# PSUM placement of the per-chunk state updates in the GLA part (PE producer and DVE consumer)

A Trainium2 kernel in raw Bass, reviewed for correctness before it was run.

## The reference

~~~python
import jax, jax.numpy as jnp
from jax import lax
import numpy as np
D_MODEL = 1024
BATCH = 1
SEQ = 512
DEPTH = 2
N_EVEN = (DEPTH + 1) // 2
N_ODD = DEPTH // 2
EPS = 1e-6
D_FF = 2816
N_MEM = 256
XA_HEADS = 4
XA_HEAD_DIM = D_MODEL // XA_HEADS
A_HEADS = 8
A_HEAD_DIM = 64
A_WIDTH = A_HEADS * A_HEAD_DIM
KV_RANK = 256
IDX_HEADS = 8
IDX_DIM = 64
TOPK_MAX = 256
Q_BLOCK = 128
B_WIDTH = D_MODEL - A_WIDTH
B_BLOCKS = 8
B_BLOCK_DIM = B_WIDTH // B_BLOCKS
CONV_W = 4
LRU_C = 8.0
EVEN_SPLITS = (A_WIDTH, KV_RANK, IDX_HEADS * IDX_DIM, IDX_DIM, IDX_HEADS, B_WIDTH, B_WIDTH)
EVEN_IN = sum(EVEN_SPLITS)
GLA_HEADS = 4
GLA_DK = D_MODEL // 2
GLA_DV = D_MODEL
GLA_DKH = GLA_DK // GLA_HEADS
GLA_DVH = GLA_DV // GLA_HEADS
GLA_GATE_RANK = 16
GLA_TAU = 16.0
GLA_CHUNK = 64
ODD_SPLITS = (GLA_DK, GLA_DK, GLA_DV, GLA_GATE_RANK, GLA_DV)
ODD_IN = sum(ODD_SPLITS)
N_FFN1_PRE, N_FFN1_POST, N_MIX_PRE, N_MIX_POST, N_XA_PRE, N_XA_POST, N_MEM_NORM, N_FFN2_PRE, N_FFN2_POST = range(9)
N_NORMS = 9
kernel_name = "hybrid_dsa_rglru_gla_macaron_block"
def _split(t, sizes):
    return jnp.split(t, np.cumsum(sizes)[:-1].tolist(), axis=-1)
def rmsnorm(x, g):
    xf = x.astype(jnp.float32)
    y = xf * lax.rsqrt(jnp.mean(xf * xf, axis=-1, keepdims=True) + EPS)
    return (y * g.astype(jnp.float32)).astype(x.dtype)
def swiglu(x, w_gu, w_down):
    g, u = jnp.split(x @ w_gu, 2, axis=-1)
    return (jax.nn.silu(g) * u) @ w_down
def causal_dwconv(x, w, b):
    y = lax.conv_general_dilated(x, w[:, None, :].astype(x.dtype), window_strides=(1,),
                                 padding=[(CONV_W - 1, 0)], dimension_numbers=('NWC', 'WIO', 'NWC'),
                                 feature_group_count=x.shape[-1])
    return y + b
def rg_lru(xc, w_ra, b_ra, w_ri, b_ri, lam):
    Bb, S, _ = xc.shape
    xb = xc.reshape(Bb, S, B_BLOCKS, B_BLOCK_DIM)
    r = jax.nn.sigmoid((jnp.einsum('bsgi,gij->bsgj', xb, w_ra) + b_ra).astype(jnp.float32)).reshape(Bb, S, B_WIDTH)
    i = jax.nn.sigmoid((jnp.einsum('bsgi,gij->bsgj', xb, w_ri) + b_ri).astype(jnp.float32)).reshape(Bb, S, B_WIDTH)
    log_a = -LRU_C * r * jax.nn.softplus(-lam.astype(jnp.float32))
    a = jnp.exp(log_a)
    b = jnp.sqrt(-jnp.expm1(2.0 * log_a)) * (i * xc.astype(jnp.float32))
    def combine(left, right):
        a1, b1 = left
        a2, b2 = right
        return a1 * a2, a2 * b1 + b2
    _, h = lax.associative_scan(combine, (a, b), axis=1)
    return h.astype(xc.dtype)
def dsa_attention(q, k, v, q_idx, k_idx, w_idx):
    Bb, S = q.shape[0], q.shape[1]
    n_blk = S // Q_BLOCK
    top_k = min(TOPK_MAX, S // 4)
    key_pos = jnp.arange(S)
    def block(args):
        qb, qib, wb, start = args
        t = start + jnp.arange(Q_BLOCK)
        sc = jnp.einsum('bqhd,bsd->bqhs', qib, k_idx, preferred_element_type=jnp.float32) * (IDX_DIM ** -0.5)
        score = jnp.einsum('bqhs,bqh->bqs', jax.nn.relu(sc), wb.astype(jnp.float32) * (IDX_HEADS ** -0.5))
        causal = key_pos[None, :] <= t[:, None]
        score = jnp.where(causal[None], score, -jnp.inf)
        _, idx = lax.top_k(score, top_k)
        kg = jax.vmap(lambda kk, ii: kk[ii])(k, idx)
        vg = jax.vmap(lambda vv, ii: vv[ii])(v, idx)
        s = jnp.einsum('bqhd,bqkhd->bqhk', qb, kg, preferred_element_type=jnp.float32) * (A_HEAD_DIM ** -0.5)
        valid = (idx <= t[None, :, None])[:, :, None, :]
        p = jax.nn.softmax(jnp.where(valid, s, -jnp.inf), axis=-1)
        return jnp.einsum('bqhk,bqkhd->bqhd', p.astype(vg.dtype), vg)
    def to_blocks(a):
        return a.reshape(Bb, n_blk, Q_BLOCK, *a.shape[2:]).swapaxes(0, 1)
    starts = jnp.arange(n_blk) * Q_BLOCK
    out = lax.map(block, (to_blocks(q), to_blocks(q_idx), to_blocks(w_idx), starts))
    return out.swapaxes(0, 1).reshape(q.shape)
def even_mixer(h, w_in, kv_norm, w_uk, w_uv, conv_w, conv_b, w_ra, b_ra, w_ri, b_ri, lam, w_out):
    Bb, S, _ = h.shape
    q, c_kv, q_i, k_i, w_i, gate_b, x_b = _split(h @ w_in, EVEN_SPLITS)
    c_kv = rmsnorm(c_kv, kv_norm)
    k = (c_kv @ w_uk).reshape(Bb, S, A_HEADS, A_HEAD_DIM)
    v = (c_kv @ w_uv).reshape(Bb, S, A_HEADS, A_HEAD_DIM)
    a_out = dsa_attention(q.reshape(Bb, S, A_HEADS, A_HEAD_DIM), k, v,
                          q_i.reshape(Bb, S, IDX_HEADS, IDX_DIM), k_i, w_i).reshape(Bb, S, A_WIDTH)
    xc = causal_dwconv(x_b, conv_w, conv_b)
    b_out = rg_lru(xc, w_ra, b_ra, w_ri, b_ri, lam) * jax.nn.gelu(gate_b)
    return jnp.concatenate([a_out, b_out], axis=-1) @ w_out
def gla_mixer(h, w_in, w_g2, b_g, head_norm, w_out):
    Bb, S, _ = h.shape
    nc = S // GLA_CHUNK
    q, k, v, g_lr, r = _split(h @ w_in, ODD_SPLITS)
    gk = jax.nn.log_sigmoid((g_lr @ w_g2 + b_g).astype(jnp.float32)) / GLA_TAU
    def chunks(a, dh):
        return a.astype(jnp.float32).reshape(Bb, nc, GLA_CHUNK, GLA_HEADS, dh).transpose(0, 1, 3, 2, 4)
    q = chunks(q, GLA_DKH) * (GLA_DKH ** -0.5)
    k = chunks(k, GLA_DKH)
    v = chunks(v, GLA_DVH)
    G = jnp.cumsum(chunks(gk, GLA_DKH), axis=3)
    G_last = G[:, :, :, -1:, :]
    q_dec = q * jnp.exp(G)
    k_inv = k * jnp.exp(-G)
    k_rem = k * jnp.exp(G_last - G)
    tril = jnp.tril(jnp.ones((GLA_CHUNK, GLA_CHUNK), dtype=bool))
    att = jnp.where(tril, jnp.einsum('bnhid,bnhjd->bnhij', q_dec, k_inv), 0.0)
    o_intra = jnp.einsum('bnhij,bnhjv->bnhiv', att, v)
    def step(state, xs):
        qd, kr, vv, dec = xs
        o = jnp.einsum('bhid,bhdv->bhiv', qd, state)
        state = dec[..., None] * state + jnp.einsum('bhjd,bhjv->bhdv', kr, vv)
        return state, o
    s0 = jnp.zeros((Bb, GLA_HEADS, GLA_DKH, GLA_DVH), jnp.float32)
    xs = (q_dec.swapaxes(0, 1), k_rem.swapaxes(0, 1), v.swapaxes(0, 1), jnp.exp(G_last[:, :, :, 0, :]).swapaxes(0, 1))
    _, o_inter = lax.scan(step, s0, xs)
    o = o_intra + o_inter.swapaxes(0, 1)
    o = o.transpose(0, 1, 3, 2, 4).reshape(Bb, S, GLA_HEADS, GLA_DVH)
    o = rmsnorm(o, head_norm).reshape(Bb, S, GLA_DV).astype(h.dtype) * jax.nn.silu(r)
    return o @ w_out
def mem_cross_attention(h, mem_n, w_q, w_kv, w_o):
    Bb, S, _ = h.shape
    M = mem_n.shape[1]
    q = (h @ w_q).reshape(Bb, S, XA_HEADS, XA_HEAD_DIM)
    k, v = jnp.split(mem_n @ w_kv, 2, axis=-1)
    k = k.reshape(Bb, M, XA_HEADS, XA_HEAD_DIM)
    v = v.reshape(Bb, M, XA_HEADS, XA_HEAD_DIM)
    s = jnp.einsum('bshd,bmhd->bhsm', q, k, preferred_element_type=jnp.float32) * (XA_HEAD_DIM ** -0.5)
    p = jax.nn.softmax(s, axis=-1)
    o = jnp.einsum('bhsm,bmhd->bshd', p.astype(v.dtype), v).reshape(Bb, S, D_MODEL)
    return o @ w_o
def setup_inputs(seed: int = 0) -> dict:
    key = jax.random.key(seed)
    ks = iter(jax.random.split(key, 32))
    f32 = jnp.float32
    def nrm(shape, fan_in):
        return jax.random.normal(next(ks), shape, f32) * (fan_in ** -0.5)
    def small(shape, scale=0.01):
        return jax.random.normal(next(ks), shape, f32) * scale
    def gain(shape):
        return 1.0 + jax.random.normal(next(ks), shape, f32) * 0.02
    u = jax.random.uniform(next(ks), (N_EVEN, B_WIDTH), f32, 0.9, 0.999)
    a_base = u ** (1.0 / LRU_C)
    lam = jnp.log(a_base) - jnp.log1p(-a_base)
    return {
        "x": jax.random.normal(next(ks), (BATCH, SEQ, D_MODEL), f32),
        "mem": jax.random.normal(next(ks), (BATCH, N_MEM, D_MODEL), f32),
        "norms": gain((DEPTH, N_NORMS, D_MODEL)),
        "ffn_w_gu": nrm((DEPTH, 2, D_MODEL, 2 * D_FF), D_MODEL),
        "ffn_w_down": nrm((DEPTH, 2, D_FF, D_MODEL), D_FF),
        "xa_w_q": nrm((DEPTH, D_MODEL, D_MODEL), D_MODEL),
        "xa_w_kv": nrm((DEPTH, D_MODEL, 2 * D_MODEL), D_MODEL),
        "xa_w_o": nrm((DEPTH, D_MODEL, D_MODEL), D_MODEL),
        "ev_w_in": nrm((N_EVEN, D_MODEL, EVEN_IN), D_MODEL),
        "ev_kv_norm": gain((N_EVEN, KV_RANK)),
        "ev_w_uk": nrm((N_EVEN, KV_RANK, A_WIDTH), KV_RANK),
        "ev_w_uv": nrm((N_EVEN, KV_RANK, A_WIDTH), KV_RANK),
        "ev_conv_w": nrm((N_EVEN, CONV_W, B_WIDTH), CONV_W),
        "ev_conv_b": small((N_EVEN, B_WIDTH)),
        "ev_w_ra": nrm((N_EVEN, B_BLOCKS, B_BLOCK_DIM, B_BLOCK_DIM), B_BLOCK_DIM),
        "ev_b_ra": small((N_EVEN, B_BLOCKS, B_BLOCK_DIM)),
        "ev_w_ri": nrm((N_EVEN, B_BLOCKS, B_BLOCK_DIM, B_BLOCK_DIM), B_BLOCK_DIM),
        "ev_b_ri": small((N_EVEN, B_BLOCKS, B_BLOCK_DIM)),
        "ev_lam": lam,
        "ev_w_out": nrm((N_EVEN, D_MODEL, D_MODEL), D_MODEL),
        "od_w_in": nrm((N_ODD, D_MODEL, ODD_IN), D_MODEL),
        "od_w_g2": nrm((N_ODD, GLA_GATE_RANK, GLA_DK), GLA_GATE_RANK),
        "od_b_g": small((N_ODD, GLA_DK), 0.1),
        "od_head_norm": gain((N_ODD, GLA_DVH)),
        "od_w_out": nrm((N_ODD, GLA_DV, D_MODEL), GLA_DV),
    }
def reference(x, mem, norms, ffn_w_gu, ffn_w_down, xa_w_q, xa_w_kv, xa_w_o,
              ev_w_in, ev_kv_norm, ev_w_uk, ev_w_uv, ev_conv_w, ev_conv_b, ev_w_ra, ev_b_ra,
              ev_w_ri, ev_b_ri, ev_lam, ev_w_out,
              od_w_in, od_w_g2, od_b_g, od_head_norm, od_w_out):
    h = x
    for layer in range(DEPTH):
        g = norms[layer]
        f = swiglu(rmsnorm(h, g[N_FFN1_PRE]), ffn_w_gu[layer, 0], ffn_w_down[layer, 0])
        h = h + 0.5 * rmsnorm(f, g[N_FFN1_POST])
        hn = rmsnorm(h, g[N_MIX_PRE])
        if layer % 2 == 0:
            e = layer // 2
            m = even_mixer(hn, ev_w_in[e], ev_kv_norm[e], ev_w_uk[e], ev_w_uv[e], ev_conv_w[e], ev_conv_b[e],
                           ev_w_ra[e], ev_b_ra[e], ev_w_ri[e], ev_b_ri[e], ev_lam[e], ev_w_out[e])
        else:
            o = layer // 2
            m = gla_mixer(hn, od_w_in[o], od_w_g2[o], od_b_g[o], od_head_norm[o], od_w_out[o])
        h = h + rmsnorm(m, g[N_MIX_POST])
        mem_n = rmsnorm(mem, g[N_MEM_NORM])
        c = mem_cross_attention(rmsnorm(h, g[N_XA_PRE]), mem_n, xa_w_q[layer], xa_w_kv[layer], xa_w_o[layer])
        h = h + rmsnorm(c, g[N_XA_POST])
        f = swiglu(rmsnorm(h, g[N_FFN2_PRE]), ffn_w_gu[layer, 1], ffn_w_down[layer, 1])
        h = h + 0.5 * rmsnorm(f, g[N_FFN2_POST])
    return h
_drawn_inputs = setup_inputs
def setup_inputs(seed=0):
    import zlib
    import numpy as np
    out = dict(_drawn_inputs(seed))
    spreads = {}
    factors = {'ev_kv_norm': 4.755,
     'ev_b_ra': 193.943,
     'ev_b_ri': 64.0,
     'od_head_norm': 200.0,
     'ev_conv_b': 6.86}
    for name, (base, spread) in spreads.items():
        noise = np.random.default_rng([zlib.crc32(name.encode()), seed]).standard_normal(out[name].shape)
        drawn = base * np.exp(spread * noise) if base else spread * noise
        out[name] = __import__('jax').numpy.asarray(drawn.astype(out[name].dtype))
    for name, factor in factors.items():
        out[name] = (out[name] * factor).astype(out[name].dtype)
    return out
~~~

## The kernel before

This version failed with a data race:

~~~text
PsumBankConflict: PSUM bank conflict (core 0): PE WRITE(ps) and the earlier PE WRITE(ps) both use PSUM bank 2, partitions 0-31, and nothing orders them: the earlier instruction is PE instruction #7548 and engine PE is only synchronized with PE instructions through #7546. PSUM collision: two Tensor Engine matmuls from different row tiles (stationary operands at SBUF partitions 0 and 64, tiling mode 64x128) write the same PSUM bank quadrant (partitions 0-127 and 0-127) without ordering. The PE array runs different row tiles of one tiling mode concurrently; on trn2 this is NRT error 1004 (PSUM_COLLISION) at 4 or more fp32 columns per matmul and silently wrong sums at 1-2 columns. Order the two with a semaphore wait, or put them on different banks. (neuron-cc's scheduler fences such pairs, in a pass concourse does not run; Tile serializes the accesses to each PSUM bank.)
Prior Instruction I-10857 :  PE Matmult out=[dt.float32@ps_set+1024:[[4096, 128], [1, 256]]] in=[dt.float32@g_v_set:[[4096, 64], [1, 256]], dt.float32@g_krt_set:[[2048, 64], [1, 128]]] start_tensor_calc=True stop_tensor_calc=True tile_size=(64, 128) tile_position=(0, 0) 
Current Instruction I-10858 :  PE Matmult out=[dt.float32@ps_set+1280:[[4096, 128], [1, 256]]] in=[dt.float32@g_v_set+262144:[[4096, 64], [1, 256]], dt.float32@g_krt_set+131072:[[2048, 64], [1, 128]]] start_tensor_calc=True stop_tensor_calc=True tile_size=(64, 128) tile_position=(64, 0)  update:S[g_u_full]++1
~~~

Parts that the change does not touch are left out, as marked.

~~~python
import numpy as np
import concourse.bass as bass
from concourse import mybir
from contextlib import ExitStack
DM, SEQ, NMEM = 1024, 512, 256
DFF = 2816
P = 128
KT = DM // P
TT = SEQ // P
FT = DFF // P
MT = NMEM // P
EPS = 1e-6
UB = 8
UW = UB * P
XH, XD = 4, 256
AH, AD = 8, 64
IH, ID = 8, 64
TOPK = min(256, SEQ // 4)
RANK = 256
LRUT = 512 // P
CONV = 4
GH, GDK, GDV = 4, 128, 256
CH = 64
GR = 16
SLOTS = 4
LATE = 3
AHEAD = 4
PARTS = [("ffn", 0, 0), ("even", 0, 0), ("cross", 0, 0), ("ffn", 0, 1),
         ("ffn", 1, 0), ("gla", 1, 0), ("cross", 1, 0), ("ffn", 1, 1)]
UNITS = {
# ... lines 31 to 36 left out
COLS = {}
# ... lines 38 to 49 left out
def trunk(nc, parts, x, mem, wstream, cols, gains, post_gains, mem_gains, head_gain, w_ra, w_ri, w_g2, out):
    f32, f32r = mybir.dt.float32, mybir.dt.float32r
    ALU, ACT, AX = mybir.AluOpType, mybir.ActivationFunctionType, mybir.AxisListType
    U, _ = unit_starts(parts)
    NU = wstream.shape[0]
    NP = len(parts)
    ctx = ExitStack()
    with ctx:
        def sb(name, shape, dt=f32):
            return ctx.enter_context(nc.sbuf_tensor(name, shape, dt))
        def sem(name):
            return ctx.enter_context(nc.semaphore(name))
# ... lines 62 to 75 left out
        with ExitStack() as own:
            def part_sb(name, shape, dt=f32):
                return own.enter_context(nc.sbuf_tensor(name, shape, dt))
            act_hi = part_sb("act_hi", [P, FT, SEQ], f32r)
            act_lo = part_sb("act_lo", [P, FT, SEQ], f32r)
        with ExitStack() as own:
            w_late = own.enter_context(nc.sbuf_tensor("w_late", [P, 2 * LATE, UW], f32r))
        with ExitStack() as own:
            def part_sb(name, shape, dt=f32):
                return own.enter_context(nc.sbuf_tensor(name, shape, dt))
# ... lines 86 to 95 left out
        with ExitStack() as own:
            def part_sb(name, shape, dt=f32):
                return own.enter_context(nc.sbuf_tensor(name, shape, dt))
# ... lines 99 to 114 left out
            with ExitStack() as early:
                e_qi = early.enter_context(nc.sbuf_tensor("e_qi", [P, 4, SEQ], f32))
                e_ck = early.enter_context(nc.sbuf_tensor("e_ck", [P, 2, SEQ], f32))
                e_ck_hi = early.enter_context(nc.sbuf_tensor("e_ck_hi", [P, 2, SEQ], f32r))
                e_ck_lo = early.enter_context(nc.sbuf_tensor("e_ck_lo", [P, 2, SEQ], f32r))
                e_xb = early.enter_context(nc.sbuf_tensor("e_xb", [P, LRUT, SEQ + 4], f32))
            e_p = part_sb("e_p", [P, 3, SEQ])
            e_pT = part_sb("e_pT", [P, 2, TT, SEQ])
        with ExitStack() as own:
            def part_sb(name, shape, dt=f32):
                return own.enter_context(nc.sbuf_tensor(name, shape, dt))
            g_q = part_sb("g_q", [P, GH, SEQ])
            g_k = part_sb("g_k", [P, GH, SEQ])
            g_kr = part_sb("g_kr", [P, GH, SEQ])
            g_krt = part_sb("g_krt", [P, TT, GH, P])
            g_v = part_sb("g_v", [P, TT, DM])
            g_r = part_sb("g_r", [P, KT, SEQ])
            g_lr = part_sb("g_lr", [GR, SEQ])
            g_w2 = part_sb("g_w2", [GR, GH * GDK])
            g_t = part_sb("g_t", [P, 2, SEQ])
            g_S = part_sb("g_S", [P, GH, 3, GDV])
            g_dec = part_sb("g_dec", [P, GH, SEQ // CH])
            g_att = part_sb("g_att", [P, 2, P])
            g_mask = part_sb("g_mask", [P, P])
            g_gain = part_sb("g_gain", [P, GDV])
            g_st = part_sb("g_st", [P, 4, TT * GH])
            g_keep = part_sb("g_keep", [P, SEQ])
        ps = ctx.enter_context(nc.psum_tensor("ps", [P, 8, SEQ], f32))
# ... lines 143 to 203 left out
        OUT = []
# ... lines 205 to 234 left out
        PROJ = {"ffn": {}, "cross": {"k": KT, "q": KT},
# ... lines 236 to 247 left out
        R_FIRST, R_BLOCKS = 2, 3
        r_done = {(UB * (j + 1 - R_FIRST) - 1) // R_BLOCKS: j for j in range(R_FIRST, KT)}
        VG = {"ffn": 0, "cross": 2, "even": 1, "gla": 2}
        V0 = [sum(VG[k] for k, _, _ in parts[:i]) for i in range(NP)]
        ATI = {"ffn": 0, "cross": XH * TT, "even": AH * TT, "gla": 0}
        ATO = {"ffn": 0, "cross": XH * 2, "even": AH // 2, "gla": 0}
# ... lines 254 to 272 left out
        def three(dst, wh, wl, xh, xl, start, stop):
            nc.tensor.matmul(dst, wh, xh, start=start, stop=False)
            nc.tensor.matmul(dst, wh, xl, start=False, stop=False)
            return nc.tensor.matmul(dst, wl, xh, start=False, stop=stop)
        def unit_tile(pe, v, like, dst, xh, xl):
            pe.wait_ge(w_ready, v + 1)
# ... lines 279 to 287 left out
        NEG, NOT_CAUSAL, TAKEN = -3.0e38, -3.4e38, -3.2e38
# ... lines 289 to 375 left out
        def _(act):
# ... lines 377 to 552 left out
            def attend(i, heads, p, st, scale, slots, out_banks, nk, direct, beside=None):
                a0, o0 = A0[i], O0[i]
                N = heads * TT
# ... lines 556 to 678 left out
            def gla(i):
                nc.scalar.dma_start(g_w2[:, :], w_g2).then_inc(gs["w2_in"], 16)
                nc.scalar.dma_start(g_gain[:, :], head_gain.to_broadcast([P, GDV])).then_inc(gs["gain_in"], 16)
                act.preload_act_table_set("natural_log_exp_and_others")
                act.wait_ge(w_free, U[i, "g_lr"] + 3)
# ... lines 684 to 723 left out
                for n in range(GH):
                    act.wait_ge(gs["krT"], n + 1)
                    nc.scalar.activation(g_krt[:, :, n, :], bank(n).rearrange("p (t c) -> p t c", t=TT), ACT.Copy)\
                        .then_inc(gs["krt"], 1)
                for step in range(TT * GH + 1):
                    w = step - 1
                    if w >= 0:
                        T, n = w // GH, w % GH
                        act.wait_ge(gs["o_full"], w + 1)
                        nc.scalar.activation(f[:, T, n * GDV:(n + 1) * GDV], bank(4 + w % 2)[:, 0:GDV], ACT.Copy)
                        if w > 0:
                            act.wait_ge(gs["osq"], w)
                        nc.scalar.activation(tmp[:, 2, 0:GDV], bank(4 + w % 2)[:, 0:GDV], ACT.Square,
                                             accum_out=g_st[:, 0, w:w + 1]).then_inc(gs["osq"], 1)
                        if n == GH - 1:
                            act.wait_ge(gs["osq"], w + 1)
                            nc.scalar.activation(g_st[:, 3, GH * T:GH * (T + 1)], g_st[:, 0, GH * T:GH * (T + 1)],
                                                 ACT.Sqrt, scale=1.0 / GDV, bias=eps[:, 0:1]).then_inc(gs["root"], 1)
                    if step in r_done:
                        gate(r_done[step])
# ... lines 744 to 763 left out
        def _(dve):
# ... lines 765 to 941 left out
            def attend(i, heads, p, pT, st, scale, slots, out_banks, nk, bias, beside=None):
                a0 = A0[i]
                N = heads * TT
# ... lines 945 to 994 left out
            def even(i):
                L = lambda k: e_lam[:, k, :]
# ... lines 997 to 1064 left out
                def factor(c, k):
                    T, R = f_r[:, c, :], tmp[:, c, :]
                    if k == 0:
                        dve.wait_ge(e["tanh"], c + 1)
                        link(nc.vector.tensor_scalar(R, R, 0.5, 0.5, ALU.mult, ALU.add))
                    elif k == 1:
                        link(nc.vector.scalar_tensor_tensor(e_t[:, 0, :], T, 1.0, R, ALU.add, ALU.mult))
                    elif k == 2:
                        link(nc.vector.tensor_scalar(e_t[:, 0, :], e_t[:, 0, :], -1.0, 2.0, ALU.mult, ALU.add))
                    elif k == 3:
                        link(nc.vector.tensor_tensor(R, R, e_t[:, 0, :], ALU.mult))
                    else:
                        dve.wait_ge(e["t2"], c + 1)
                        nc.vector.tensor_scalar(f_i[:, c, :], R, 2.0, -1.0, ALU.mult, ALU.add).then_inc(e["bv"], 1)
                r = 0
                for seg, n in (("x_b", 4), ("uk", 1), ("uv", 1), ("gate", 4), ("q", 4)):
                    for q in range(n):
                        split_units(i, seg, 1, q)
                        for _ in range(4):
                            take(r)
                            r += 1
                def recurrence(step):
                    if step < 12:
                        for n in (2 * step - 4, 2 * step - 3):
                            factor(n // 5, n % 5)
                    c, k = divmod(step - 13, 5)
                    if not 0 <= c < LRUT:
                        return
                    if k == 0:
                        dve.wait_ge(e["sqrt"], c + 1)
                        link(nc.vector.tensor_tensor(e_t[:, 0, :], f_r[:, c, :], tmp[:, c, :], ALU.mult))
                    elif k == 1:
                        dve.wait_ge(e["t2"], c + 1)
                        link(nc.vector.tensor_tensor(e_t[:, 0, :], e_t[:, 0, :], e_xc[:, c, :], ALU.mult))
                    elif k == 2:
                        dve.wait_ge(e["bv"], LRUT)
                        link(nc.vector.tensor_tensor_scan(e_t[:, 1, :], f_i[:, c, :], e_t[:, 0, :], 0.0,
                                                          ALU.mult, ALU.add))
                    elif k == 3:
                        dve.wait_ge(e["gelu"], c + 1)
                        nc.vector.tensor_tensor(e_xc[:, c, :], e_t[:, 1, :], e_gate[:, c, :], ALU.mult)\
                            .then_inc(e["y"], 1)
                    else:
                        dve.wait_ge(e["y_hi"], c + 1)
                        nc.vector.tensor_tensor(x_lo[:, 4 + c, :], e_xc[:, c, :], x_hi[:, 4 + c, :].bitcast(f32),
                                                ALU.subtract).then_inc(e["y_ready"], 1)
                dve.wait_ge(e["tri"], 1)
                attend(i, AH, e_p, e_pT, e_st, AD ** -0.5, even_slots, 1, lambda t: t + 1,
                       lambda t: e_tri[:, :] if t == 0 else e_sc[:, t - 1, 0:(t + 1) * P], recurrence)
                output(i, "out", KT // 2)
            def gla(i):
                split_units(i, "g_lr", 1)
                project(i, "q", GH)
                project(i, "k", GH)
                dve.wait_ge(gs["keep"], 2)
                for n in range(GH):
                    z = g_kr[:, n, :]
                    split_units(i, "v", 1, 2 * n)
                    dve.wait_ge(gs["ln"], n + 1)
                    if n > 0:
                        dve.wait_ge(gs["e"], 2 * n)
                    link(nc.vector.scalar_tensor_tensor(tmp[:, 1, :], z, 0.0, tmp[:, 0, :], ALU.min, ALU.subtract))
                    nc.vector.tensor_tensor_scan(tmp[:, 2, :], g_keep[:, :], tmp[:, 1, :], 0.0, ALU.mult, ALU.add)\
                        .then_inc(gs["G"], 1)
                    dve.wait_ge(gs["G"], 2 * n + 1)
                    G = tmp[:, 2, :].rearrange("p (c t) -> p c t", t=CH)
                    nc.vector.tensor_tensor(tmp[:, 3, :].rearrange("p (c t) -> p c t", t=CH),
                                            G[:, :, CH - 1:CH].to_broadcast([P, SEQ // CH, CH]), G, ALU.subtract)\
                        .then_inc(gs["G"], 1)
                    split_units(i, "v", 1, 2 * n + 1)
                    dve.wait_ge(p_free, PT0[i, "k"] + GH + 2)
                    dve.wait_ge(gs["e"], 2 * n + 2)
                    nc.vector.tensor_copy(g_dec[:, n, :],
                                          g_t[:, 0, :].rearrange("p (c t) -> p c t", t=CH)[:, :, CH - 1])
                    nc.vector.scalar_tensor_tensor(g_q[:, n, :], g_q[:, n, :], GDK ** -0.5, g_t[:, 0, :],
                                                   ALU.mult, ALU.mult).then_inc(gs["qk"], 1)
                    nc.vector.tensor_tensor(z, g_k[:, n, :], tmp[:, 3, :], ALU.mult).then_inc(gs["qk"], 1)
                    nc.vector.tensor_tensor(g_k[:, n, :], g_k[:, n, :], g_t[:, 1, :], ALU.mult).then_inc(gs["qk"], 1)
                for j in range(R_FIRST):
                    split_lo(dve, U[i, "r"] + j + AHEAD)
                dve.wait_ge(gs["qk"], 3 * GH)
                dve.wait_ge(gs["zero"], 1)
                dve.wait_ge(gs["mask"], 3)
                for w in range(TT * GH):
                    T, n = w // GH, w % GH
                    dve.wait_ge(gs["att_full"], w + 1)
                    if w >= 2:
                        dve.wait_ge(gs["o_full"], w - 1)
                    nc.vector.copy_predicated(g_att[:, w % 2, :], g_mask[:, :].bitcast(mybir.dt.int32),
                                              bank(w % 2)[:, 0:P]).then_inc(gs["att"], 1)
                    dve.wait_ge(gs["u_full"], w + 1)
                    for a in range(2):
                        c = 2 * T + a
                        if c == SEQ // CH - 1:
                            break
                        new, up = g_S[:, n, (c + 1) % 3, :], bank(2 + w % 2)[:, a * GDV:(a + 1) * GDV]
                        if c == 0:
                            ins = nc.vector.tensor_copy(new, up)
                        else:
                            ins = nc.vector.scalar_tensor_tensor(new, g_S[:, n, c % 3, :], g_dec[:, n, c:c + 1], up,
                                                                 ALU.mult, ALU.add)
                        link(ins) if a == 0 and c != SEQ // CH - 2 else ins.then_inc(gs["S"], 1)
                    if w in r_done:
                        split_lo(dve, U[i, "r"] + r_done[w] + AHEAD)
                    if w % GH == GH - 1 and T > 0:
                        mean(T - 1)
                        normed(T - 1)
                mean(TT - 1)
                normed(TT - 1)
                for T in range(TT):
                    gated(i, T)
                output(i, "out", KT // 2)
            def mean(T):
                dve.wait_ge(gs["osq"], GH * (T + 1))
                inv = g_st[:, 1, GH * T:GH * (T + 1)]
                link(nc.vector.tensor_scalar(inv, g_st[:, 0, GH * T:GH * (T + 1)], 1.0 / GDV, EPS, ALU.mult, ALU.add))
                link(nc.vector.reciprocal(inv, inv))
            def normed(T):
                if T == 0:
                    dve.wait_ge(gs["gain_in"], 16)
                dve.wait_ge(gs["root"], T + 1)
                at = slice(GH * T, GH * (T + 1))
                link(nc.vector.tensor_tensor(g_st[:, 2, at], g_st[:, 1, at], g_st[:, 3, at], ALU.mult))
                for n in range(GH):
                    o = f[:, T, n * GDV:(n + 1) * GDV]
                    nc.vector.scalar_tensor_tensor(o, o, g_st[:, 2, T * GH + n:T * GH + n + 1], g_gain[:, :],
                                                   ALU.mult, ALU.mult).then_inc(gs["on"], 1)
            def gated(i, T):
                if T >= 2:
                    dve.wait_ge(gs["y_ready"], 2 * (T - 1))
                for b in range(2):
                    dve.wait_ge(gs["oT"], 2 * T + b + 1)
                    if T == 0 and b == 0:
                        dve.wait_ge(p_free, PT0[i, "r"] + KT + 2)
                    y = tmp[:, 2 * (T % 2) + b, :].rearrange("p (k c) -> p k c", k=4)
                    nc.vector.tensor_tensor(y, bank(2 * (T % 2) + b).rearrange("p (k c) -> p k c", k=4),
                                            g_r[:, 4 * b:4 * b + 4, T * P:(T + 1) * P], ALU.mult).then_inc(gs["y"], 1)
                for b in range(2):
                    dve.wait_ge(gs["y_hi"], 2 * T + b + 1)
                    y = tmp[:, 2 * (T % 2) + b, :].rearrange("p (k c) -> p k c", k=4)
                    nc.vector.tensor_tensor(x_lo[:, 4 * b:4 * b + 4, T * P:(T + 1) * P], y,
                                            x_hi[:, 4 * b:4 * b + 4, T * P:(T + 1) * P].bitcast(f32),
                                            ALU.subtract).then_inc(gs["y_ready"], 1)
            for i in range(NP):
                lower = norm(i)
                if parts[i][0] == "ffn":
                    ffn(i)
                elif parts[i][0] == "cross":
                    cross(i, lower)
                elif parts[i][0] == "even":
                    even(i)
                else:
                    gla(i)
            last_update()
        @block.tensor
        def _(pe):
            pe.sem_inc(w_free, 2)
            pe.wait_ge(consts, 5)
            def turn_x(i, t):
                pe.wait_ge(xs_ready, TT * i + t + 1)
                if t >= 2:
                    pe.wait_ge(x_ready, 2 * TT * i + 2 * (t - 2) + 2)
                for b in range(2):
                    for k in range(4):
                        last = nc.tensor.transpose(bank(4 + 2 * (t % 2) + b)[:, k * P:(k + 1) * P],
                                                   f[:, t, (4 * b + k) * P:(4 * b + k + 1) * P], ident[:, :])
                    last.then_inc(xT_ready, 1)
            def norm(i, banks):
                u0, h0 = U[i, UNITS[parts[i][0]][0][0]], SEQ // 2
                def half_unit(q, hf):
                    u = u0 + q
                    wh, wl = weights(u)
                    tokens = slice(hf * h0, (hf + 1) * h0)
                    pe.wait_ge(w_ready, u + 1)
                    if hf == 0 and i > 0:
                        pe.wait_ge(f_ready, TT * (2 * i - 1) + banks[q] + 1)
                    for b in range(UB):
                        if q == 0 and b % 4 == 0:
                            pe.wait_ge(x_ready, 2 * TT * i + TT * (hf + 1) - (1 if b == 0 else 0))
                        at = slice(b * P, (b + 1) * P)
                        last = three(bank(banks[q])[:, tokens], wh[:, at], wl[:, at],
                                     x_hi[:, b, tokens], x_lo[:, b, tokens], b == 0, b == UB - 1)
                    return last
                if i == 0:
                    turn_x(i, 0)
                    turn_x(i, 1)
                half_unit(0, 0)
                half_unit(1, 0)
                turn_x(i, 2)
                half_unit(2, 0)
                turn_x(i, 3)
# ... lines 1256 to 1309 left out
            def streamed(dst, ah, al, wh, wl, start, stop):
                nc.tensor.matmul(dst, ah, wh, start=start, stop=False)
                nc.tensor.matmul(dst, ah, wl, start=False, stop=False)
                return nc.tensor.matmul(dst, al, wh, start=False, stop=stop)
            def project_tile(i, seg, j, xh, xl, w=SEQ):
                u, t = U[i, seg] + j, PT0[i, seg] + j
# ... lines 1316 to 1333 left out
            def attend(i, heads, p, pT, nk, scores, mix, direct):
                a0 = A0[i]
                N = heads * TT
                for step in range(N + 4):
# ... lines 1338 to 1341 left out
                    if 2 <= step < N + 2:
# ... lines 1343 to 1346 left out
                        for k in range(nk(s2 % TT)):
                            last = nc.tensor.transpose(bank(2 + s2 % 2)[:, k * P:(k + 1) * P],
                                                       p[:, s2 % 3, k * P:(k + 1) * P], ident[:, :])
                        last.then_inc(at_t, 1)
# ... lines 1351 to 1354 left out
            def mem_turn(i):
                c = ncross[i + 1]
                pe.wait_ge(f_ready, TT * (2 * i + 1))
                for m in range(MT):
                    pe.wait_ge(mem_n, MT * c + m + 1)
                    for b in range(2):
                        for k in range(4):
                            last = nc.tensor.transpose(bank(4 + 2 * m + b)[:, k * P:(k + 1) * P],
                                                       c_mem[:, m, (4 * b + k) * P:(4 * b + k + 1) * P], ident[:, :])
                        last.then_inc(memT_ready, 1)
            def cross(i):
# ... lines 1366 to 1382 left out
                def scores(g, t, dst):
                    for j in range(2):
                        last = nc.tensor.matmul(dst[:, 0:NMEM], c_qT[:, 2 * g + j, t * P:(t + 1) * P],
                                                c_kT[:, 2 * g + j, :], start=j == 0, stop=j == 1)
                    return last
                def mix(g):
                    if g > 0:
                        pe.wait_ge(at_olo, O0[i] + 2 * g)
                    for o in range(2):
                        for m in range(MT):
                            last = nc.tensor.matmul(bank(4 + o), c_v[:, m, g * XD + o * P:g * XD + (o + 1) * P],
                                                    c_pT[:, g % 2, m, :], start=m == 0, stop=m == MT - 1)
                        last.then_inc(at_o, 1)
# ... lines 1396 to 1402 left out
            def even(i):
# ... lines 1404 to 1408 left out
                for k in range(2):
                    pe.wait_ge(e["sq"], k + 1)
                    last = nc.tensor.matmul(bank(4), ones[:, :], tmp[:, k, :], start=k == 0, stop=k == 1)
                last.then_inc(e["ssq"], 1)
                pe.wait_ge(p_free, PT0[i, "kw_idx"] + 3)
                for t in range(TT):
                    last = nc.tensor.transpose(bank(3)[:, t * IH:(t + 1) * IH], e_wi[:, t * P:(t + 1) * P],
                                               ident[0:IH, 0:IH])
                last.then_inc(e["wT"], 1)
                pe.wait_ge(e["w"], 1)
                for n in range((TT - 1) * IH):
                    b, hd = n // IH + 1, n % IH
                    p0 = hd % 2 * ID
                    if n >= 2:
                        pe.wait_ge(e["relu"], n - 1)
                    nc.tensor.matmul(bank(2 + n % 2)[:, 0:(b + 1) * P], e_qi[p0:p0 + ID, hd // 2, b * P:(b + 1) * P],
                                     e_k2[p0:p0 + ID, 0:(b + 1) * P], start=True, stop=True).then_inc(e["s"], 1)
                project(i, "x_b", 4, x_hi, x_lo)
# ... lines 1427 to 1439 left out
                pe.wait_ge(e["bd"], 64)
                pe.wait_ge(v_ready, V0[i] + 1)
                pe.wait_ge(e["relu"], (TT - 1) * IH)
                for n in range(2 * LRUT):
                    pe.wait_ge(e["conv"], n % LRUT + 1)
                    if n >= 6:
                        pe.wait_ge(e["sig"], n - 5)
                    nc.tensor.matmul(bank(gate_bank[n]), e_bd[:, n // LRUT, n % LRUT, :], e_xc[:, n % LRUT, :],
                                     start=True, stop=True).then_inc(e["gates"], 1)
                project(i, "q", 4, x_hi, x_lo)
                pe.wait_ge(p_free, PT0[i, "q"] + 4 + 2)
                pe.wait_ge(e["sig"], 2 * LRUT)
                def scores(g, t, dst):
                    p0, w = g % 2 * AD, (t + 1) * P
                    return nc.tensor.matmul(dst[:, 0:w], e_qT[p0:p0 + AD, g // 2, t * P:(t + 1) * P],
                                            e_kT[p0:p0 + AD, g // 2, 0:w], start=True, stop=True)
                def mix(g):
                    p0, j = g % 2 * AD, g // 2
                    if g % 2 == 0 and j >= 2:
                        pe.wait_ge(at_olo, O0[i] + j - 1)
                    for k in range(TT):
                        last = nc.tensor.matmul(bank(4 + j % 2)[p0:p0 + AD, k * P:SEQ], e_v[:, k, g * AD:(g + 1) * AD],
                                                e_pT[:, g % 2, k, k * P:SEQ], start=k == 0, stop=k == TT - 1)
                    if g % 2:
                        last.then_inc(at_o, 1)
                attend(i, AH, e_p, e_pT, lambda t: t + 1, scores, mix, False)
                pe.wait_ge(at_olo, O0[i] + AH // 2)
                pe.wait_ge(e["y_ready"], LRUT)
                output(i, "out", KT // 2, x_hi, x_lo)
            def gla(i):
                t0 = PT0[i, "g_lr"]
                pe.wait_ge(p_free, t0 + 2)
                norm(i, (t0 % 2, 1 - t0 % 2, 2, 3))
                project(i, "q", GH, x_hi, x_lo, done=3)
                pe.wait_ge(gs["w2_in"], 16)
                for n in range(GH):
                    nc.tensor.matmul(bank(4 + n), g_w2[:, n * GDK:(n + 1) * GDK], g_lr[:, :], start=True, stop=True)\
                        .then_inc(gs["z_full"], 1)
                project(i, "k", GH, x_hi, x_lo)
                pe.wait_ge(gs["z"], GH)
                values(i, "v", 0, 4, 0, x_hi, x_lo, TT, 4)
                pe.wait_ge(p_free, PT0[i, "k"] + GH + 2)
                values(i, "v", 1, 4, 4, x_hi, x_lo, TT, 0)
                pe.wait_ge(v_ready, V0[i] + 1)
                r0 = PT0[i, "r"]
                def gate(n):
                    j, b = divmod(n, UB)
                    u = U[i, "r"] + j
                    wh, wl = weights(u)
                    if b == 0:
                        pe.wait_ge(p_free, r0 + j + 1)
                        pe.wait_ge(w_ready, u + 1)
                    at = slice(b * P, (b + 1) * P)
                    last = three(proj_bank(i, r0 + j), wh[:, at], wl[:, at], x_hi[:, b, :], x_lo[:, b, :],
                                 b == 0, b == UB - 1)
                    if b == UB - 1:
                        last.then_inc(w_free, 1)
                for n in range(R_FIRST * UB):
                    gate(n)
                pe.wait_ge(v_ready, V0[i] + 2)
                for n in range(GH):
                    pe.wait_ge(gs["qk"], 3 * n + 2)
                    for t in range(TT):
                        last = nc.tensor.transpose(bank(n)[:, t * P:(t + 1) * P], g_kr[:, n, t * P:(t + 1) * P],
                                                   ident[:, :])
                    last.then_inc(gs["krT"], 1)
                pe.wait_ge(gs["krt"], GH)
                pe.wait_ge(gs["qk"], 3 * GH)
                def mixed(w):
                    T, n = w // GH, w % GH
                    pe.wait_ge(gs["att"], w + 1)
                    pe.wait_ge(gs["S"], w + 1)
                    if w >= 2:
                        pe.wait_ge(gs["osq"], w - 1)
                    dst = bank(4 + w % 2)
                    nc.tensor.matmul(dst[:, 0:GDV], g_att[:, w % 2, :], g_v[:, T, n * GDV:(n + 1) * GDV],
                                     start=True, stop=False, skip_group_check=True)
                    for a in range(2):
                        c = 2 * T + a
                        if c == 0:
                            continue
                        last = nc.tensor.matmul(dst[a * CH:(a + 1) * CH, 0:GDV], g_q[:, n, c * CH:(c + 1) * CH],
                                                g_S[:, n, c % 3, :], start=False, stop=a == 1, skip_group_check=True)
                    last.then_inc(gs["o_full"], 1)
                for w in range(TT * GH + 1):
                    if w < TT * GH:
                        T, n = w // GH, w % GH
                        if w >= 2:
                            pe.wait_ge(gs["att"], w - 1)
                        nc.tensor.matmul(bank(w % 2)[:, 0:P], g_k[:, n, T * P:(T + 1) * P], g_q[:, n, T * P:(T + 1) * P],
                                         start=True, stop=True).then_inc(gs["att_full"], 1)
                        if w >= 2:
                            pe.wait_ge(gs["S"], w - 1)
                        for a in range(2):
                            rows = slice(a * CH, (a + 1) * CH)
                            last = nc.tensor.matmul(bank(2 + w % 2)[:, a * GDV:(a + 1) * GDV], g_krt[rows, T, n, :],
                                                    g_v[rows, T, n * GDV:(n + 1) * GDV], start=True, stop=True)
                        last.then_inc(gs["u_full"], 1)
                        for n in range(R_BLOCKS * w, R_BLOCKS * (w + 1)):
                            gate(R_FIRST * UB + n)
                    if w >= 1:
                        mixed(w - 1)
                for T in range(TT):
                    pe.wait_ge(gs["on"], GH * (T + 1))
                    if T >= 2:
                        pe.wait_ge(gs["y"], 2 * (T - 1))
                    for b in range(2):
                        for k in range(4):
                            last = nc.tensor.transpose(bank(2 * (T % 2) + b)[:, k * P:(k + 1) * P],
                                                       f[:, T, (4 * b + k) * P:(4 * b + k + 1) * P], ident[:, :])
                        last.then_inc(gs["oT"], 1)
                pe.wait_ge(gs["y_ready"], 2 * TT)
                output(i, "out", KT // 2, x_hi, x_lo)
            for i in range(NP):
                if parts[i][0] == "ffn":
                    ffn(i)
                elif parts[i][0] == "cross":
                    cross(i)
                elif parts[i][0] == "even":
                    even(i)
                else:
                    gla(i)
def square_units(w):
    K, N = w.shape
    kb = -(-K // UW) * UB
    padded = np.zeros((kb * P, N), w.dtype)
    padded[:K] = w
    return padded.reshape(kb // UB, UB, P, N // P, P).transpose(3, 0, 2, 1, 4).reshape(-1, P, UW)
def padded_columns(w, n):
    out = np.zeros((w.shape[0], n), w.dtype)
    out[:, :w.shape[1]] = w
    return out
def row_units(w):
    K, N = w.shape
    return w.reshape(K // (2 * P), 2, P, N // 512, 512).transpose(3, 0, 2, 1, 4).reshape(-1, P, UW)
def weight_stream(a, parts):
    units = []
    for kind, l, k in parts:
        if kind == "ffn":
            gu = square_units(a["ffn_w_gu"][l, k])
            units.append(gu.reshape(2, FT, P, UW).transpose(1, 0, 2, 3).reshape(-1, P, UW))
            units.append(row_units(a["ffn_w_down"][l, k]))
        elif kind == "cross":
            kv = a["xa_w_kv"][l]
            units += [square_units(kv[:, :DM]), row_units(kv[:, DM:]), square_units(a["xa_w_q"][l]),
                      row_units(a["xa_w_o"][l])]
        elif kind == "even":
            e = l // 2
            w = a["ev_w_in"][e]
            q, ckv, qi, ki, wi, gate, xb = np.split(w, np.cumsum([512, RANK, IH * ID, ID, IH, 512]), axis=1)
            units += [square_units(qi), square_units(ckv),
                      square_units(padded_columns(np.concatenate([ki, wi], 1), P)), square_units(xb)]
            uk = a["ev_w_uk"][e].reshape(2, P, 4, P).transpose(1, 2, 0, 3).reshape(1, P, UW)
            units += [uk, row_units(a["ev_w_uv"][e]), square_units(gate), square_units(q),
                      row_units(a["ev_w_out"][e])]
        else:
            o = l // 2
            q, k_, v, g, r = np.split(a["od_w_in"][o], np.cumsum([512, 512, DM, GR]), axis=1)
            units += [square_units(padded_columns(g, P)), square_units(q), square_units(k_), row_units(v),
                      square_units(r), row_units(a["od_w_out"][o])]
    return np.ascontiguousarray(np.concatenate(units))
def arrays_for(a, parts):
    a = {k: np.asarray(v) for k, v in a.items()}
    norms = a["norms"]
    pre = {"ffn": (0, 7), "even": (2, 2), "gla": (2, 2), "cross": (4, 4)}
    post = {"ffn": (1, 8), "even": (3, 3), "gla": (3, 3), "cross": (5, 5)}
    def column(v):
        return v.reshape(-1, P).T
    cols = [column(a["ev_kv_norm"][0])]
    cols += [a["ev_conv_w"][0].reshape(CONV, LRUT, P).transpose(2, 1, 0).reshape(P, -1)]
    cols += [column(a[n][0]) for n in ("ev_conv_b", "ev_b_ra", "ev_b_ri", "ev_lam", "od_b_g")]
    return {
        "x": a["x"][0], "mem": a["mem"][0], "wstream": weight_stream(a, parts),
        "cols": np.ascontiguousarray(np.concatenate(cols, 1)),
        "gains": np.stack([norms[l, pre[kind][k]] for kind, l, k in parts]),
        "post_gains": np.stack([norms[l, post[kind][k]] for kind, l, k in parts]),
        "mem_gains": np.ascontiguousarray(norms[:, 6]),
        "head_gain": a["od_head_norm"][:1],
        "w_ra": a["ev_w_ra"][0], "w_ri": a["ev_w_ri"][0], "w_g2": a["od_w_g2"][0],
    }
def kernel(**inputs):
    import concourse.bacc as _bacc
    from concourse.bass_utils import run_bass_kernel_spmd as _run
    nc = _bacc.Bacc("TRN2", target_bir_lowering=False, num_devices=1)
    arrays = {f"in_{k}": np.ascontiguousarray(v) for k, v in arrays_for(inputs, PARTS).items()}
    args = [nc.dram_tensor(k, v.shape, mybir.dt.from_np(v.dtype), kind="ExternalInput").ap() for k, v in arrays.items()]
    out = nc.dram_tensor("out_0_dram", (SEQ, DM), mybir.dt.float32, kind="ExternalOutput").ap()
    trunk(nc, PARTS, *args, out)
    r = _run(nc, [arrays], core_ids=[0])
    return r.results[0]["out_0_dram"].reshape(1, SEQ, DM)
~~~

## The change

For each token tile and head, the GLA loop computes two 64-token outer products k_rem^T v, one per chunk. They run on the upper and lower row tiles of the PE array, and DVE folds them into the running state `g_S`. The change gives each row tile its own PSUM bank (`bank(2 + a)`) so that the two concurrent row tiles never write the same bank. Double buffering over `w` is kept by alternating the two 256-column halves of each bank. Producer and consumer use the same new address.

~~~diff
--- before.py
+++ after.py
@@ -1156,9 +1156,9 @@
                     for a in range(2):
                         c = 2 * T + a
                         if c == SEQ // CH - 1:
                             break
-                        new, up = g_S[:, n, (c + 1) % 3, :], bank(2 + w % 2)[:, a * GDV:(a + 1) * GDV]
+                        new, up = g_S[:, n, (c + 1) % 3, :], bank(2 + a)[:, w % 2 * GDV:(w % 2 + 1) * GDV]
                         if c == 0:
                             ins = nc.vector.tensor_copy(new, up)
                         else:
                             ins = nc.vector.scalar_tensor_tensor(new, g_S[:, n, c % 3, :], g_dec[:, n, c:c + 1], up,
@@ -1531,9 +1531,9 @@
                         if w >= 2:
                             pe.wait_ge(gs["S"], w - 1)
                         for a in range(2):
                             rows = slice(a * CH, (a + 1) * CH)
-                            last = nc.tensor.matmul(bank(2 + w % 2)[:, a * GDV:(a + 1) * GDV], g_krt[rows, T, n, :],
+                            last = nc.tensor.matmul(bank(2 + a)[:, w % 2 * GDV:(w % 2 + 1) * GDV], g_krt[rows, T, n, :],
                                                     g_v[rows, T, n * GDV:(n + 1) * GDV], start=True, stop=True)
                         last.then_inc(gs["u_full"], 1)
                         for n in range(R_BLOCKS * w, R_BLOCKS * (w + 1)):
                             gate(R_FIRST * UB + n)
~~~

## The check

The check is the build for the chip, then a run in the instruction-level simulator with its race detector on. The run must end, and the outputs must be finite and agree with the reference within bounds. The ways it can end:

A. it passes
B. a data race: two accesses to the same memory (SBUF, PSUM or DRAM) that nothing orders, a PSUM bank conflict among them
C. a semaphore race: a wait that different increments can meet, or an increment or clear that is not ordered with a wait and can change what the wait sees
D. deadlock or hang: instructions wait on each other for ever, whether the build finds the cycle, the simulator stops, or the run times out
E. NaN or inf turns up in an output or on the way
F. wrong values: finite, but they differ from the reference by more than the check allows
G. a read of memory that was never written or still holds another tile's data, or an access out of bounds
H. the build refuses the kernel: no space, an operand or instruction that the hardware rules do not allow, or a check of the builder such as low-precision accumulation
I. the chip stops the program with an error

## The review, before the run

**The old conflict.** At one `w`, the a=0 matmul (partitions 0–63) writes bank 2 and the a=1 matmul (64–127) writes bank 3. Across trips, bank 2 only sees row tile 0 and bank 3 only row tile 64. The reported PE/PE collision is closed.

**Addresses.** PE and DVE both use `bank(2 + a)[:, w % 2 * GDV:(w % 2 + 1) * GDV]`. The halves are 0:256 and 256:512, 1 KiB each in a 2 KiB bank. Nothing is out of bounds and the values agree. `start=True` clears the written-bits of the whole bank, but each update is one matmul with nothing to accumulate, so this is harmless.

**Banks across trips: the place that deserves the least trust.** Before, `bank(2 + w % 2)` put trip w and trip w+1 in different banks. The wait `if w >= 2: pe.wait_ge(gs["S"], w - 1)` was then exactly enough, because it proves that DVE finished trip w-2. Now every trip writes both banks 2 and 3. A bank-safe reuse needs DVE to have finished trip w-1, that is S >= w.

With numbers:
- Trip 0: PE writes banks 2 and 3, columns 0:256, and raises `u_full` to 1.
- DVE waits `u_full >= 1`, then runs `tensor_copy` from bank 2 and `scalar_tensor_tensor` from bank 3.
- PE issues nine gate matmuls and enters trip 1. Both `w >= 2` guards are skipped. It writes banks 2 and 3, columns 256:512.
- PE first waits for S >= 1 in `mixed(0)`, which comes after the trip 1 update matmuls.

Could another wait order them by chance?
- `gate(16)` waits `p_free >= r0 + 3`, which appears to need only the evacuation of r tile 0, and `w_ready` for unit r+2. DVE splits units r+4 and r+5 before its loop, so r+2 is already done.
- ACT's first step in this loop that depends on DVE waits for `o_full >= 1`, which follows `mixed(0)`.

No edge runs from DVE's trip 0 reads to PE's trip 1 writes. The steady state has the same gap: the `mixed(w-2)` ahead of trip w proves only S >= w-1.

The columns are disjoint, but that does not help. The Trainium skill's PSUM page says a TensorE write and a VectorE read in one bank and quadrant collide even at disjoint columns. The earlier report also compared disjoint columns (+1024 and +1280), and it judged by synchronisation, not elapsed time. The gate matmuls may give DVE time to finish, but they create no order. The expected report is a PSUM bank conflict between a PE write and a DVE read on bank 2 or 3, around w=1.

**Other checks.**
- S counts: one increment per w. For T=3, the c=6 update increments and c=7 breaks. Total 16, and `mixed` waits up to 16. No deadlock.
- `u_full`: one increment on the second matmul. The skill's TensorE page says matmuls complete in program order, so this covers both.
- `g_S` slots: slot c%3 is rewritten four trips later, after `u_full` of that trip. That follows the `mixed` that read it.
- `g_att`: two buffers, guarded by `o_full >= w - 1`. Bank `w % 2` for the attention product alternates per trip and is guarded by `att >= w - 1`.
- Output banks 4 and 5: alternate by w, guarded by `osq >= w - 1`.
- Entry to the loop: banks 0–3 held the k_rem transposes, and PE waits `krt >= GH`.
- Numerics and dtypes are unchanged, with float32 throughout this path.

**Repair.** Either wait for S >= w before the update matmuls, which loses overlap, or use a separate bank for each pair (w % 2, a).

A 5%, B 91%, C 1%, D 1%, E 0%, F 1%, G 0%, H 1%, I 0%.

Forecast: B.

## The result

The version failed with a data race.

~~~text
PsumBankConflict: PSUM bank conflict (core 0): DVE READ(ps) and the earlier PE WRITE(ps) both use PSUM bank 2, partitions 0-31, and nothing orders them: the earlier instruction is PE instruction #7560 and engine DVE is only synchronized with PE instructions through #7549. Two engines may not access one 2048-byte PSUM bank within the same 32-partition quadrant at the same time, reads included and whether or not their bytes overlap (here partitions 0-127 on PE and 0-127 on DVE): the bank is one single-ported RAM per partition and the hardware does not arbitrate. On trn2 the NEFF runs to completion and NRT reports TRAINIUM_NC_ERROR_TYPE_PSUM_COLLISION (NRT_EXEC_COMPLETED_WITH_ERR, code 1004), a colliding read can return corrupted data and a colliding Activation or DVE write is mostly dropped; measured for every pairing of a PE write, an Activation read or write and a DVE read or write in one block, clean across quadrants and across banks. Order the two with a semaphore wait, or put them on different banks. (neuron-cc's scheduler fences such pairs, in a pass concourse does not run; Tile serializes the accesses to each PSUM bank.)
Prior Instruction I-10871 :  PE Matmult out=[dt.float32@ps_set+1280:[[4096, 128], [1, 256]]] in=[dt.float32@g_v_set+256:[[4096, 64], [1, 256]], dt.float32@g_krt_set+128:[[2048, 64], [1, 128]]] start_tensor_calc=True stop_tensor_calc=True tile_size=(64, 128) tile_position=(0, 0) 
Current Instruction I-4460 : DVE TensorCopy wait:S[g_u_full]>=1 out=[dt.float32@g_S_set+256:[[3072, 128], [1, 256]]] in=[dt.float32@ps_set+1024:[[4096, 128], [1, 256]]]  update:S[stat_link]++1
~~~

## The repair

A later version passed the same check. Against the failing version:

~~~diff
--- before.py
+++ after.py
@@ -1151,19 +1151,19 @@
                     if w >= 2:
                         dve.wait_ge(gs["o_full"], w - 1)
                     nc.vector.copy_predicated(g_att[:, w % 2, :], g_mask[:, :].bitcast(mybir.dt.int32),
                                               bank(w % 2)[:, 0:P]).then_inc(gs["att"], 1)
                     dve.wait_ge(gs["u_full"], w + 1)
                     for a in range(2):
                         c = 2 * T + a
                         if c == SEQ // CH - 1:
                             break
-                        new, up = g_S[:, n, (c + 1) % 3, :], bank(2 + a)[:, w % 2 * GDV:(w % 2 + 1) * GDV]
+                        new, up = g_S[:, n, (c + 1) % 3, :], bank(2 + a)[:, 0:GDV]
                         if c == 0:
                             ins = nc.vector.tensor_copy(new, up)
                         else:
                             ins = nc.vector.scalar_tensor_tensor(new, g_S[:, n, c % 3, :], g_dec[:, n, c:c + 1], up,
                                                                  ALU.mult, ALU.add)
                         link(ins) if a == 0 and c != SEQ // CH - 2 else ins.then_inc(gs["S"], 1)
                     if w in r_done:
                         split_lo(dve, U[i, "r"] + r_done[w] + AHEAD)
                     if w % GH == GH - 1 and T > 0:
@@ -1522,23 +1522,23 @@
                                                 g_S[:, n, c % 3, :], start=False, stop=a == 1, skip_group_check=True)
                     last.then_inc(gs["o_full"], 1)
                 for w in range(TT * GH + 1):
                     if w < TT * GH:
                         T, n = w // GH, w % GH
                         if w >= 2:
                             pe.wait_ge(gs["att"], w - 1)
                         nc.tensor.matmul(bank(w % 2)[:, 0:P], g_k[:, n, T * P:(T + 1) * P], g_q[:, n, T * P:(T + 1) * P],
                                          start=True, stop=True).then_inc(gs["att_full"], 1)
-                        if w >= 2:
-                            pe.wait_ge(gs["S"], w - 1)
+                        if w >= 1:
+                            pe.wait_ge(gs["S"], w)
                         for a in range(2):
                             rows = slice(a * CH, (a + 1) * CH)
-                            last = nc.tensor.matmul(bank(2 + a)[:, w % 2 * GDV:(w % 2 + 1) * GDV], g_krt[rows, T, n, :],
+                            last = nc.tensor.matmul(bank(2 + a)[:, 0:GDV], g_krt[rows, T, n, :],
                                                     g_v[rows, T, n * GDV:(n + 1) * GDV], start=True, stop=True)
                         last.then_inc(gs["u_full"], 1)
                         for n in range(R_BLOCKS * w, R_BLOCKS * (w + 1)):
                             gate(R_FIRST * UB + n)
                     if w >= 1:
                         mixed(w - 1)
                 for T in range(TT):
                     pe.wait_ge(gs["on"], GH * (T + 1))
                     if T >= 2:
~~~

## Which parts matter

Each of these was run through the same check:

- only the part of the repair at lines 1160 to 1160 (from `new, up = g_S[:, n, (c + 1) % 3, :], bank(2 + a)[:, w % 2 * GDV:(w % 2`) of the failing version: failed with a data race, as before
- only the part of the repair at lines 1531 to 1535 (from `if w >= 2:`) of the failing version: gave wrong values ("output 0 (1, 512, 1024): relative error 1.379e-01 (under 2e-2 is asked for); farthest at (0, 192, 205): 0.381077378988266 for 4.355986595153809")

## Why

**The fault.** The change moved each row tile's update into its own bank, so both sides use `bank(2 + a)[:, w % 2 * GDV:(w % 2 + 1) * GDV]`. Trips now alternate between column halves of the same two banks. In the old layout, `bank(2 + w % 2)`, they alternated between banks. The wait in front of the matmuls stayed as it was:

`if w >= 2:` / `pe.wait_ge(gs["S"], w - 1)`

That wait proves only that DVE has finished trip w-2. It was enough while trip w-1 used the other bank. Now DVE may still be reading trip w-1's half of the bank that PE is about to write. The halves share no byte, but the tool judges per bank and 32-partition quadrant.

**The message, decoded.** The DVE `TensorCopy` reads `ps_set+1024`, which is bank 2, columns 0:256. It waits for `g_u_full` >= 1 and writes `g_S_set+256`, which is head 0, slot 1. That is w=0, a=0.

The PE matmul writes `ps_set+1280`, which is bank 2, columns 256:512. Its operands are `g_v_set+256` and `g_krt_set+128`, so it is head 1 of tile 0, on row tile 0. That is w=1, a=0.

The instruction numbers fit. In the first report the a=0 matmul of w=0 is #7548. The a=1 matmul follows it and carries the `u_full` increment, so it is #7549, which is as far as DVE is synchronised. After it PE issues three gates of three matmuls (#7550 to #7558), the attention matmul of w=1 (#7559) and the reported write (#7560).

PE skips both `w >= 2` guards in trip 1. Its first wait on `S` is in `mixed(0)`, after the update matmuls. The report shows no synchronisation between the write and the read in either direction.

**The repair.** The line that removes the race is the new wait, `if w >= 1:` / `pe.wait_ge(gs["S"], w)`. `S` reaches w only when DVE has made its last state update of trip w-1, so PE enters banks 2 and 3 after those reads. `mixed(w - 1)` already waits for the same value of `S`, but only after the update matmuls and the gates. The repair takes that wait earlier. It cures the missing order and does not merely quieten the check.

The other lines drop the alternating half: both sides now use `[:, 0:GDV]`. Under the new wait there is one trip in flight per bank, so the second half buys nothing.

**What the runs of parts decide.**
- Line 1160 alone changes only the column DVE reads, and the race remained. Choosing columns does not order the engines.
- Lines 1531 to 1535 alone contain the wait and the PE address. That run got as far as comparing values, so no race was reported. It then gave wrong values: PE wrote columns 0:256 on every trip while DVE read columns 256:512 on odd w, which no update matmul wrote. The relative error was 1.379e-01. The two address edits must go together.

**What is not settled.** Changing only the wait and leaving both alternating addresses should be the smallest cure, because the addresses already agreed. That was not run. How much overlap the earlier wait costs was not shown either.

## On a chip

Yes, if the two accesses overlap in time: the Trainium skill's page on PSUM says a TensorE write and a VectorE read in one bank and quadrant raise a collision error (status 1004) even at disjoint columns, and the read can return wrong data. The code does not forbid the overlap, but no chip run is shown, so how often the two would actually meet is not settled.

## The review in hindsight

The review was right in letter, banks, engines and trip. The deciding step was to compare the unchanged wait with the new rotation: "Now every trip writes both banks 2 and 3. A bank-safe reuse needs DVE to have finished trip w-1, that is S >= w." It then found that the first wait on `S` in trip 1 comes too late, in `mixed(0)`, and that no other edge orders the pair. Its first repair is the wait that the passing version uses.

It allowed that the gate matmuls "may give DVE time to finish", and rightly did not count that as order. The report lists PE's trip-1 write as the earlier access and DVE's trip-0 read as the current one, so in the simulator's order the write came first.

There is one small flaw. Its second repair, "a separate bank for each pair (w % 2, a)", was not counted against the eight banks. Four update banks, two for attention and two for output take all eight. The gates run in the same loop and need a PSUM destination too, so that layout does not fit as stated.

## What to carry to other kernels

When a PSUM double buffer moves from separate banks to halves of one bank, recount every wait that guards its reuse: counted in banks, the buffer depth falls from two to one, so the wait must cover the previous trip. Disjoint columns do not separate two engines, because collisions go by bank and 32-partition quadrant. When fixing one pair of colliding accesses, check every other pair on the same banks, including the consumer of the previous trip. Change producer and consumer addresses together: in the run of lines 1531 to 1535 the new wait cleared the race, but only the producer's address had changed and the values were wrong.
